# A change to a kernel

A Trainium2 kernel in raw Bass. Each change is traced through the code before it is run; then its result is given, and at the end why.

## The inputs

From the reference program:

~~~python
D_MODEL = 1024
BATCH = 1
SEQ = 256
DEPTH = 1
DEC_BATCH = 8
DEC_SEQ = 1
PAST_LEN = 2048
PAGE_SIZE = 128
N_META = 16
DN_HEADS = 4
DN_DK = 128
DN_DV = 128
DN_QK_W = DN_HEADS * DN_DK
DN_V_W = DN_HEADS * DN_DV
DN_CONV = 4
DN_CHUNK = 64
RW_HEADS = 8
RW_N = 64
RW_W = RW_HEADS * RW_N
RW_W_RANK = 64
RW_A_RANK = 64
RW_G_RANK = 128
PEER_HEADS = 8
PEER_NKEYS = 128
PEER_N = PEER_NKEYS * PEER_NKEYS
PEER_QDIM = 256
PEER_HALF = PEER_QDIM // 2
PEER_TOPK = 16
PEER_BLOCK = 256
NORM_EPS = 1e-6
GN_EPS = 64e-5
N_QKV = 2 * DN_QK_W + DN_V_W
O_Z = N_QKV
O_BETA = O_Z + DN_V_W
O_ALPHA = O_BETA + DN_HEADS
O_RW = O_ALPHA + DN_HEADS
N_RW = 3 * RW_W + RW_W_RANK + RW_A_RANK + RW_G_RANK
O_GATE = O_RW + N_RW
N_IN = O_GATE + 2 * D_MODEL
kernel_name = 'hybrid_deltanet_rwkv7_peer_meta_step'
~~~

The reference program's inputs, by name, type and shape:

~~~text
x_prompt: float32 [1, 256, 1024]
x_sample: float32 [8, 1, 1024]
cache_dn_conv: float32 [1, 8, 3, 1536]
state_dn: float32 [1, 8, 4, 128, 128]
cache_rw_shift: float32 [1, 8, 1, 1792]
state_rw: float32 [1, 8, 8, 64, 64]
meta_tokens: float32 [16, 1024]
ln1: float32 [1, 1024]
w_in: float32 [1, 1024, 5896]
dn_conv_w: float32 [1, 4, 1536]
dn_a_log: float32 [1, 4]
dn_dt_bias: float32 [1, 4]
dn_norm_w: float32 [1, 128]
rw_mu: float32 [1, 1792]
rw_w0: float32 [1, 512]
rw_w2: float32 [1, 64, 512]
rw_a0: float32 [1, 512]
rw_a2: float32 [1, 64, 512]
rw_g2: float32 [1, 128, 512]
rw_k_k: float32 [1, 512]
rw_k_a: float32 [1, 512]
rw_r_k: float32 [1, 8, 64]
rw_gn_w: float32 [1, 512]
rw_gn_b: float32 [1, 512]
w_up_dn: float32 [1, 512, 1024]
w_up_rw: float32 [1, 512, 1024]
w_out: float32 [1, 1024, 1024]
ln2: float32 [1, 1024]
peer_wq: float32 [1, 1024, 2048]
peer_keys: float32 [1, 8, 2, 128, 128]
peer_u: float32 [1, 16384, 1024]
peer_v: float32 [1, 16384, 1024]
ln_f: float32 [1024]
~~~

## The kernel

This version passes the check below. Parts that the changes do not touch are left out, as marked.

~~~python
from contextlib import ExitStack
import concourse.bass as bass
from concourse import mybir
F32 = mybir.dt.float32
U32 = mybir.dt.uint32
ALU = mybir.AluOpType
ACT = mybir.ActivationFunctionType
AX = mybir.AxisListType.X
D = 1024
KT = D // 128
SEQ, META, NS = 256, 16, 8
PAD = 16
TC, NCH = 96, 3
NP = TC * NCH
NC = NP + NS
T0 = PAD + META
NX = NC - T0
DH, DK = 4, 128
RH, RN = 8, 64
NQKV, OZ, OBETA, ORW, NRW = 1536, 1536, 2048, 2056, 1792
OGATE = ORW + NRW
PH, PK, PT = 8, 128, 16
SLOT = 4096
NCAND = 54
PAIRS = [(0, 1, 16), (1, 1, 8), (2, 2, 5), (4, 4, 3), (8, 8, 1)]
LEVELS = 6
EDEC = float(2.718281828459045 ** -0.5)
GELU_C = 0.7978845608028654
NEG = -3.0e38
PAR = [("ln1", 8), ("conv", 48), ("mu", 14), ("w0", 4), ("a0", 4), ("k_k", 4), ("k_a", 4), ("r_k", 4),
       ("gn_w", 4), ("gn_b", 4), ("dn_norm", 1)]
PAR_AT = {name: sum(n for _, n in PAR[:i]) for i, (name, _) in enumerate(PAR)}
PAR_ROWS = sum(n for _, n in PAR)
class Steps:
    def __init__(self, eng, sem, base=0):
        self.eng, self.sem, self.n, self.base = eng, sem, 0, base
    def __call__(self, instruction):
        instruction.then_inc(self.sem, 1)
        self.n += 1
    def sync(self, lag=0):
        if self.n > lag:
            self.eng.wait_ge(self.sem, self.base + self.n - lag)
class Signal:
    def __init__(self, sem, before):
        self.sem, self.before = sem, before
    def at(self, n):
        return self.before + n
def series(sem, *counts):
    return [Signal(sem, sum(counts[:i])) for i in range(len(counts))]
def hybrid_step(nc, x_prompt, x_sample, cache_dn_conv, state_dn, cache_rw_shift, state_rw, meta_tokens, ln1, w_in,
                dn_conv_w, dn_a_log, dn_dt_bias, dn_norm_w, rw_mu, rw_w0, rw_w2, rw_a0, rw_a2, rw_g2, rw_k_k,
                rw_k_a, rw_r_k, rw_gn_w, rw_gn_b, w_up_dn, w_up_rw, w_out, ln2, peer_wq, peer_keys, peer_u,
                peer_v, ln_f, y_prompt, y_sample, p_conv, p_dn, p_shift, p_rw, s_conv, s_dn, s_shift, s_rw):
    with ExitStack() as ctx:
        sb_all = ctx.enter_context(nc.sbuf_tensor("sb_all", [128, 52900], F32))
        bank = [ctx.enter_context(nc.psum_tensor(f"bank{i}", [128, 512], F32)) for i in range(8)]
        def sem(name):
            return ctx.enter_context(nc.semaphore(name))
        def view(at, *shape):
            n = 1
            for s in shape:
                n *= s
            v = sb_all[:, at:at + n]
            if len(shape) == 2:
                v = v.rearrange("p (a b) -> p a b", a=shape[0])
            if len(shape) == 3:
                v = v.rearrange("p (a b c) -> p a b c", a=shape[0], b=shape[1])
            return v
        def psv(b, n, *shape, at=0):
            size = 1
            for s in shape:
                size *= s
            v = bank[b][0:n, at:at + size]
            if len(shape) == 2:
                v = v.rearrange("p (a b) -> p a b", a=shape[0])
            if len(shape) == 3:
                v = v.rearrange("p (a b c) -> p a b c", a=shape[0], b=shape[1])
            return v
        def row(v, n, *shape):
            return v.unsqueeze(len(v.shape)).broadcast_to([n, *shape])
        at = [0]
        def take(n):
            at[0] += n
            return at[0] - n
        W = take(3 * SLOT)
        wslot = [view(W + i * SLOT, KT, 512) for i in range(3)]
        ident = view(take(128), 128)
# ... lines 88 to 114 left out
        XN = take(KT * NC)
        xnT = view(XN, KT, NC)
        A, B, C, E, G, H = take(3588), take(4158), take(4144), take(4736), take(4608), take(2368)
# ... lines 118 to 142 left out
        def gates(n):
            return view(G + 12 * NP + n * NX if n < 4 else A + (n - 4) * NX if n < 12 else G + (n - 12) * NX, NX)
# ... lines 145 to 149 left out
        dec, edec, dst = view(A, 12, TC), view(A + 1152, 12, TC), view(A + 2304, 12, TC)
# ... lines 151 to 158 left out
        S = A + 8 * NX
# ... lines 160 to 167 left out
        def item(name, source, slot, width=512):
            use = sum(1 for i in items if i[2] == slot)
            items.append((name, source, slot, width, use))
        def wcols(w, lo, n):
            return w[0].rearrange("(k p) n -> p k n", p=128)[:, :, lo:lo + n]
# ... lines 173 to 266 left out
        rows_in = sem("rows_in")
        keys_in = sem("keys_in")
        sc_sent = sem("sc_sent")
        y_sent = sem("y_sent")
        pst_t = sem("pst_t")
        svt_t = sem("svt_t")
        gbs_ready = sem("gbs_ready")
# ... lines 274 to 295 left out
        score = sem("score")
        score_used = sem("score_used")
        u_free = sem("u_free")
        v_free = sem("v_free")
        idx_ready = sem("idx_ready")
        topk_step = sem("topk_step")
        cv_ready = sem("cv_ready")
        gexp_ready = sem("gexp_ready")
        gelu_step = sem("gelu_step")
        gelu_in = sem("gelu_in")
        tanh_ready = sem("tanh_ready")
        w_ready = sem("w_ready")
        diag_ready = sem("diag_ready")
        fsq = sem("fsq")
        froot = sem("froot")
        y_ready = sem("y_ready")
# ... lines 312 to 334 left out
        htok = view(T, 3, D)
        xn2 = view(C + 512, 3, D)
# ... lines 337 to 340 left out
        ssc = view(I1, 2048)
        ln2row, lnfrow, xsrep = view(I2, D), view(I2 + D, D), view(I2 + 2 * D, D)
        zero512 = view(I4, 512)
        sc_all = view(E, 17, 256)
        uring = [view(A + j * D, D) for j in range(8)]
        vring = [view(W + j * D, D) for j in range(8)]
        squares = view(G, D)
        diag = view(G + 8 * NX, 8, 128)
        onehot = view(G + 8 * NX + D, PT, NCAND)
        ORDER = (0, 2, 1)
        small = [T + 3072]
        def tiny(*shape):
            n = 1
            for s in shape:
                n *= s
            small[0] += n
            assert small[0] <= T + 4608
            return view(small[0] - n, *shape)
# ... lines 359 to 362 left out
        cv, posf, eidf, ncv0 = tiny(2, PT), tiny(PT), tiny(PT), tiny(2)
        iota = tiny(NCAND)
        gexp, gsum, hdot, wgt = tiny(4, PT), tiny(4, 1), tiny(2, PT), tiny(2, PT)
        g1, g2 = tiny(PT), tiny(PT)
        selh, sel = tiny(8, 8), tiny(8)
        key_i = ctx.enter_context(nc.sbuf_tensor("key_i", [128, 2 * PT], U32))
        pos_i = ctx.enter_context(nc.sbuf_tensor("pos_i", [128, PT], U32))
        idx = ctx.enter_context(nc.sbuf_tensor("idx", [128, 4 * PT], U32))
        def emit_sample_rwkv_in(sp):
            sp.wait_ge(svt_ready.sem, svt_ready.at(6))
            for b in range(NS):
                for half in range(2):
                    p = 64 * half + 8 * b
                    sp.dma_start(svp[p:p + 8].rearrange("p x n -> p (x n)"),
                                 svt[b:b + 1].rearrange("p h x n -> p h (x n)")).then_inc(svp_in, 16)
            sp.wait_ge(svp_in, 16 * 16)
            for half in range(2):
                sp.dma_start(strw[64 * half:64 * half + 64],
                             state_rw[0].rearrange("b h v k -> (b h) v k")[:, 32 * half:32 * half + 32, :]
                             ).then_inc(strw_in, 16)
        def emit_sample_rwkv_out(sp):
            sp.wait_ge(yv_ready, 1)
            sp.wait_ge(dn_r_done, 1)
            for b in range(NS):
                for half in range(2):
                    p = 64 * half + 8 * b
                    sp.dma_start(ytok[b:b + 1].rearrange("p (h n) -> p h n", n=RN)[:, :, 32 * half:32 * half + 32],
                                 yv[p:p + 8]).then_inc(ytok_in, 16)
            for half in range(2):
                sp.dma_start(s_rw[0].rearrange("b h v k -> (b h) v k")[:, 32 * half:32 * half + 32, :],
                             strw[64 * half:64 * half + 64]).then_inc(strw_sent, 16)
        def emit_states_in(sp, heads):
            for h in heads:
                sp.dma_start(st[:, 8 * h:8 * h + 8, :], state_dn[0, :, h].rearrange("b k v -> k b v")).then_inc(st_in, 16)
        def emit_state_outputs(sp):
            sp.wait_ge(dn_s_done, NCH)
            sp.dma_start(p_dn[0, 0].rearrange("h k v -> k h v"),
                         s_dn_p.rearrange("p (h v) -> p h v", h=4)).then_inc(state_sent, 16)
            sp.wait_ge(pst_ready.sem, pst_ready.at(1))
            sp.dma_start(p_rw[0, 0].rearrange("h v k -> v h k"), prwo[0:64]).then_inc(state_sent, 16)
        def emit_x_again(sp):
            for i in range(2):
                sp.dma_start(htok[:, i, :], x_prompt[0, 128 * i:128 * i + 128]).then_inc(x_again, 16)
            sp.dma_start(htok[0:NS, 2, :], x_sample[:, 0]).then_inc(x_again, 16)
        def emit_sample_states(sp):
            for h in range(DH):
                sp.wait_ge(outer_used, 2 * h + 2)
                sp.dma_start(s_dn[0, :, h].rearrange("b k v -> k b v"), st[:, 8 * h:8 * h + 8, :]).then_inc(st_sent, 16)
        def emit_norm_rows(sp):
            sp.wait_ge(branches_ready, 1)
            sp.dma_start(ln2row, ln2.broadcast_to([128, D])).then_inc(rows_in, 16)
            sp.dma_start(lnfrow, ln_f.rearrange("(a d) -> a d", a=1).broadcast_to([128, D])).then_inc(rows_in, 16)
        def emit_peer_io(sp):
            sp.wait_ge(xn2_ready, 3)
            for h in range(PH):
                sp.dma_start(xsrep[NS * h:NS * h + NS], xn2[0:NS, 2, :]).then_inc(sc_sent, 16)
            sp.wait_ge(score_used, 12)
            sp.wait_ge(score_free.sem, score_free.at(1))
            for h in range(PH):
                sp.dma_start(sc_all[NS * h:NS * h + NS, 8, :], ssc[0:NS, 256 * h:256 * h + 256]).then_inc(sc_sent, 16)
            for n, i in enumerate(ORDER):
                sp.wait_ge(y_ready, n + 1)
                sp.dma_start(y_prompt[0, 128 * i:128 * i + 128] if i < 2 else y_sample[:, 0],
                             xn2[0:128 if i < 2 else NS, i, :]).then_inc(y_sent, 16)
            sp.wait_ge(y_sent, 48)
            for s, n in ((out_dma, 16), (shift_sent, 32), (conv_sent, 32), (state_sent, 32), (strw_sent, 32), (st_sent, 64)):
                sp.wait_ge(s, n)
        UNITS, LAG = 17, PT
        NSLOT = UNITS * PT
        PE_SLOTS = NSLOT - 8
        FINAL_AT = (9, 10)
        TILES = ((0, 0, 8 * PT), (2, 8 * PT, 9 * PT), (1, 9 * PT, PE_SLOTS))
        def unit_rows(u):
            return NS * PH if u == 8 else 128
        def gather(pool, ring, landed, table, i):
            u, j = i // PT, i % PT
            n, c = unit_rows(u), PT * (u % 4) + j
            pool.indirect_dma_start(ring[i % 8][0:n], None, table[0],
                                    bass.IndirectOffsetOnAxis(ap=idx[0:n, c:c + 1], axis=0)
                                    ).then_inc(landed[i % 8], 16)
        def sample_rwkv(pool, step):
            g = nc.gpsimd
            pool.wait_ge(svp_in, 16 * 16)
            pool.wait_ge(strw_in, 32)
            def over_v(x):
                return svp[:, x, :].unsqueeze(1).broadcast_to([128, 16, 64])
            def over_k(x):
                return row(x, 128, 16, 64)
            def summed(out):
                n = 32
                while n > 1:
                    step(g.tensor_tensor(prod[:, :, 0:n], prod[:, :, 0:n], prod[:, :, n:2 * n], ALU.add))
                    step.sync()
                    n //= 2
                return g.tensor_tensor(out, prod[:, :, 0], prod[:, :, 1], ALU.add)
            step(g.tensor_copy(vhalf[0:64], svp[0:64, 3, 0:32]))
            step.sync()
            step(g.tensor_copy(vhalf[64:128], svp[64:128, 3, 32:64]))
            step.sync()
            for half in range(2):
                vs = slice(16 * half, 16 * half + 16)
                s_ = strw[:, vs, :]
                step(g.tensor_tensor(prod, s_, over_v(4), ALU.mult))
                step.sync()
                step(g.tensor_tensor(s_, s_, over_v(1), ALU.mult))
                step(summed(sa[:, vs]))
                step.sync()
                step(g.tensor_tensor(prod, over_v(5), over_k(sa[:, vs]), ALU.mult))
                step.sync()
                step(g.tensor_tensor(s_, s_, prod, ALU.subtract))
                step.sync()
                step(g.tensor_tensor(prod, over_v(2), over_k(vhalf[:, vs]), ALU.mult))
                step.sync()
                step(g.tensor_tensor(s_, s_, prod, ALU.add))
                step.sync()
                step(g.tensor_tensor(prod, s_, over_v(0), ALU.mult))
                step.sync()
                ins = summed(yv[:, vs])
                if half == 0:
                    step(ins)
                    step.sync()
            ins.then_inc(yv_ready, 1)
        def pool_peer(pool, step):
            pool.wait_ge(h_used, 6)
            step(nc.gpsimd.iota(iota, [[1, NCAND]], base=0, channel_multiplier=0, allow_small_or_imprecise_dtypes=True))
            step(nc.gpsimd.memset(selh, 0.0))
            step(nc.gpsimd.memset(zero512, 0.0))
            step.sync()
            nc.gpsimd.affine_select(out=selh, in_=selh, pattern=[[-8, 8], [-1, 8]], compare_op=ALU.not_equal, fill=1.0,
                                    base=0, channel_multiplier=1).then_inc(consts, 1)
            for i in range(NSLOT + LAG):
                if i < NSLOT:
                    if i % PT == 0:
                        pool.wait_ge(idx_ready, i // PT + 1)
                    pool.wait_ge(u_free, i + 1)
                    gather(pool, uring, u_in, peer_u, i)
                if i >= LAG:
                    pool.wait_ge(v_free, i - LAG + 1)
                    gather(pool, vring, v_in, peer_v, i - LAG)
        def pe_rest(pe, mm, project):
            pe.wait_ge(rw_s_done, NCH)
# ... lines 504 to 536 left out
            def outer_product(n):
                h, half = n // 2, n % 2
                pe.wait_ge(spread_ready, h + 1)
                if n >= 2:
                    pe.wait_ge(outer_used, n - 1)
                mm(psv(6 + n % 2, 128, 4, 128), stok[0:NS, 1, 128 * h:128 * h + 128],
                   spread[0:NS, 4 * half:4 * half + 4, :]).then_inc(outer, 1)
# ... lines 544 to 586 left out
            for hp in range(4):
                slot = wait_w(pe, f"wq{hp}")
                for q in range(4):
                    n = 4 * hp + q
# ... lines 591 to 596 left out
                if hp == 2:
                    pe.wait_ge(query_ready, 12)
                    pe.sem_inc(v_free, 8)
                pe.wait_ge(query_used.sem, query_used.at(4 * hp + 4))
                for i in range(3):
                    n = 3 * hp + i
                    if n >= 4:
                        pe.wait_ge(score_used, n - 3)
                    rows, cols = (128, slice(128 * i, 128 * i + 128)) if i < 2 else (NS, slice(SEQ, SEQ + NS))
                    for q in range(4):
                        ins = mm(psv(4 + n % 4, rows, 128, at=128 * q), qT[:, hp % 2, q, cols], keysT[:, 4 * hp + q, :])
                    ins.then_inc(score, 1)
            pe.wait_ge(score_used, 12)
            pe.wait_ge(consts, 2)
            for t, first, last in TILES:
                for i in range(first, last):
                    rows, out_rows = (NS * PH, NS) if t == 2 else (128, 128)
                    pe.wait_ge(v_in[i % 8], 16 * (i // 8 + 1))
                    pe.wait_ge(diag_ready, i + 1)
                    for half in range(2):
                        ins = mm(psv(2 * t + half, out_rows, 512), diag[0:rows, i % 8, 0:out_rows],
                                 vring[i % 8][0:rows, 512 * half:512 * half + 512], start=i == first, stop=i == last - 1)
                    ins.then_inc(v_free, 1)
        def act_rest(act, step, fn, evacuate):
            act.wait_ge(pst_t, 1)
# ... lines 622 to 628 left out
            act.wait_ge(osq_sum, 1)
            fn(sdv[:, 6, :], psv(6, 128, 32), ACT.Sqrt, scale=1.0 / DK, bias=eps[:, 0:1]).then_inc(oroot.sem, 1)
            act.wait_ge(tokd_t, 1)
            step(fn(stok[0:NS, 0, :], psv(4, NS, 512)))
# ... lines 633 to 636 left out
            for i, n in enumerate((128, 128, NS)):
                act.wait_ge(h_used, 6)
                fn(scratch[0:n], htok[0:n, i, :], ACT.Square, accum_out=ss[0:n, i:i + 1]).then_inc(hsq, 1)
                act.wait_ge(hsq, i + 1)
                fn(rs[0:n, i:i + 1], ss[0:n, i:i + 1], ACT.Sqrt, scale=1.0 / D, bias=eps[0:n, 0:1]).then_inc(hroot, 1)
            for i, n in enumerate((128, 128, NS)):
                for half in range(2):
# ... lines 644 to 646 left out
            act.wait_ge(consts, 2)
            act.wait_ge(st_sent, 64)
            act.wait_ge(state_sent, 32)
            fn(sc_all[:, 8, :], zero512[:, 0:256]).then_inc(score_free.sem, 1)
            def softmax_exp(u):
                act.wait_ge(cv_ready, u + 1)
                fn(gexp[:, u % 4, :], cv[:, u % 2, :], ACT.Exp, bias=ncv0[:, u % 2:u % 2 + 1],
                   accum_out=gsum[:, u % 4, :]).then_inc(gexp_ready, 1)
            for hp in range(4):
                for q in range(4):
                    n = 4 * hp + q
                    if hp >= 2:
                        act.wait_ge(score, 3 * hp - 3)
                    act.wait_ge(query_ready, n + 1)
                    fn(qT[:, hp % 2, q, :], psv(q, 128, NX)).then_inc(query_used.sem, 1)
                for i in range(3):
                    n = 3 * hp + i
                    act.wait_ge(score, n + 1)
                    if i < 2:
                        dst = sc_all[:, 9 * i + 2 * hp:9 * i + 2 * hp + 2, :].rearrange("p u n -> p (u n)")
                    else:
                        dst = ssc[0:NS, 512 * hp:512 * hp + 512]
                    fn(dst, psv(4 + n % 4, 128 if i < 2 else NS, 512)).then_inc(score_used, 1)
            def final_root(order):
                i = ORDER[order]
                n = 128 if i < 2 else NS
                act.wait_ge(fsq, order + 1)
                step(fn(squares[0:n], htok[0:n, i, :], ACT.Square, accum_out=ss[0:n, i:i + 1]))
                step.sync()
                fn(rs[0:n, i:i + 1], ss[0:n, i:i + 1], ACT.Sqrt, scale=1.0 / D, bias=eps[0:n, 0:1]).then_inc(froot, 1)
            softmax_exp(0)
            softmax_exp(1)
            for u in range(UNITS):
                n = unit_rows(u)
                act.wait_ge(gelu_in, u + 1)
                fn(g2[0:n], g1[0:n], ACT.Tanh, scale=GELU_C).then_inc(tanh_ready, 1)
                act.wait_ge(w_ready, u + 1)
                for j in range(PT):
                    i = PT * u + j
                    if i >= PE_SLOTS:
                        break
                    act.wait_ge(v_free, i + 1)
                    out, src = (diag[:, j % 8, :], ident) if n == 128 else (diag[0:n, j % 8, 0:NS], sel[0:n])
                    fn(out, src, scale=wgt[0:n, u % 2, j:j + 1]).then_inc(diag_ready, 1)
                    if j == 7 and u in FINAL_AT:
                        final_root(FINAL_AT.index(u))
                    if j == 11 and u + 2 < UNITS:
                        softmax_exp(u + 2)
            final_root(2)
        def vec_rest(dve, step, v, tt, ts, stt, pc):
            dve.wait_ge(dn_o, NCH)
            step(v.tensor_copy(gbs[0:NS, 0:4, :], row(gt[0:NS, 3, :], NS, 4, 128)))
# ... lines 699 to 733 left out
            def new_states(n):
                h, half = n // 2, n % 2
                if half == 0:
                    if h > 0:
                        dve.wait_ge(outer, n)
                    tt(spread[0:NS], stok[0:NS, 0, 128 * h:128 * h + 128].unsqueeze(1).broadcast_to([NS, NS, 128]),
                       row(ident[0:NS, 0:NS], NS, NS, 128), ALU.mult).then_inc(spread_ready, 1)
                dve.wait_ge(outer, n + 1)
                for b in range(4):
# ... lines 743 to 759 left out
            for n in range(6):
# ... lines 761 to 766 left out
                h_ = htok[0:rows, i, 512 * half:512 * half + 512]
                tt(h_, h_, psv(n, rows, 512), ALU.add).then_inc(h_used, 1)
            dve.wait_ge(rows_in, 32)
            for i, n in enumerate((128, 128, NS)):
                dve.wait_ge(hroot, i + 1)
                step(v.reciprocal(rs[0:n, i:i + 1], rs[0:n, i:i + 1]))
                step.sync()
                stt(xn2[0:n, i, :], htok[0:n, i, :], rs[0:n, i:i + 1], ln2row[0:n], ALU.mult, ALU.mult).then_inc(xn2_ready, 1)
            dve.wait_ge(consts, 2)
            step(v.tensor_reduce(sel, selh.rearrange("p h b -> p b h"), AX, ALU.add))
            dve.wait_ge(strw_sent, 32)
            dve.sem_inc(u_free, 8)
            dve.wait_ge(score_used, 1)
            NTOP = 31
            def topk(u):
                k = Steps(dve, topk_step, u * NTOP)
                src = sc_all[:, u, :].rearrange("p (x n) -> p x n", x=2)
                h = u if u < 8 else u - 9
                c, q = PT * (u % 4), u % 2
                if u == 8:
                    dve.wait_ge(score_used, 12)
                    dve.wait_ge(sc_sent, 16 * 16)
                else:
                    dve.wait_ge(score_used, 3 * (h // 2) + (1 if u < 8 else 2))
                if u >= 4:
                    dve.wait_ge(v_free, 8 + PT * (u - 3))
                if u >= 2:
                    dve.wait_ge(gexp_ready, u - 1)
# ... lines 795 to 828 left out
                k(v.max_index(pos_i[:, 8:16], cv[:, q, 8:16], candm))
                ts(ncv0[:, q:q + 1], cv[:, q, 0:1], -1.0, None, ALU.mult).then_inc(cv_ready, 1)
                k.sync()
                k(v.tensor_copy(posf, pos_i[:, :]))
# ... lines 833 to 837 left out
                k(v.tensor_reduce(eidf, onehot, AX, ALU.add))
                assert k.n == NTOP, k.n
                k.sync()
                v.tensor_copy(idx[:, c:c + PT], eidf).then_inc(idx_ready, 1)
            NGELU = 5
            def dots(u):
                n = unit_rows(u)
                x = xn2[:, 0, :] if u < 8 else xsrep[0:n] if u == 8 else xn2[:, 1, :]
                for j in range(PT):
                    i = PT * u + j
                    dve.wait_ge(u_in[i % 8], 16 * (i // 8 + 1))
                    v.tensor_tensor_reduce(uring[i % 8][0:n], uring[i % 8][0:n], x, 1.0, 0.0, ALU.mult, ALU.add,
                                           hdot[0:n, u % 2, j:j + 1]).then_inc(u_free, 1)
            def weights(u):
                n, q = unit_rows(u), u % 2
                h = hdot[0:n, q, :]
                a, b = g1[0:n], g2[0:n]
                k = Steps(dve, gelu_step, u * NGELU)
                if u >= 2:
                    dve.wait_ge(diag_ready, PT * (u - 1))
                dve.wait_ge(u_free, PT * u + (PT + 8))
                k(tt(a, h, h, ALU.mult))
                k.sync()
                k(ts(a, a, 0.044715, 1.0, ALU.mult, ALU.add))
                k.sync()
                tt(a, a, h, ALU.mult).then_inc(gelu_in, 1)
                dve.wait_ge(gexp_ready, u + 1)
                k(v.reciprocal(gsum[0:n, u % 4, :], gsum[0:n, u % 4, :]))
                dve.wait_ge(tanh_ready, u + 1)
                k(stt(b, b, 1.0, h, ALU.add, ALU.mult))
                k.sync()
                k(tt(b, b, gexp[0:n, u % 4, :], ALU.mult))
                k.sync()
                ts(wgt[0:n, q, :], b, gsum[0:n, u % 4, :], 0.5, ALU.mult, ALU.mult).then_inc(w_ready, 1)
                assert k.n == NGELU
            def final_sum(order):
                i = ORDER[order]
                n = 128 if i < 2 else NS
                dve.wait_ge(v_free, 8 + TILES[order][2])
                for half in range(2):
                    h_ = htok[0:n, i, 512 * half:512 * half + 512]
                    ins = tt(h_, h_, psv(2 * i + half, n, 512), ALU.add)
                    if half == 0:
                        step(ins)
                ins.then_inc(fsq, 1)
            def final(order):
                i = ORDER[order]
                n = 128 if i < 2 else NS
                dve.wait_ge(froot, order + 1)
                step(v.reciprocal(rs[0:n, i:i + 1], rs[0:n, i:i + 1]))
                step.sync()
                stt(xn2[0:n, i, :], htok[0:n, i, :], rs[0:n, i:i + 1], lnfrow[0:n], ALU.mult, ALU.mult).then_inc(y_ready, 1)
            topk(0)
            topk(1)
            for u in range(UNITS):
                dots(u)
                weights(u)
                if u in FINAL_AT:
                    final_sum(FINAL_AT.index(u))
                if u + 2 < UNITS:
                    topk(u + 2)
                if u in FINAL_AT:
                    final(FINAL_AT.index(u))
            for i in range(PE_SLOTS, NSLOT):
                dve.wait_ge(v_in[i % 8], 16 * (i // 8 + 1))
                dve.wait_ge(w_ready, UNITS)
                step.sync()
                step(stt(htok[:, 1, :], vring[i % 8], wgt[:, (UNITS - 1) % 2, i % PT:i % PT + 1], htok[:, 1, :],
                         ALU.mult, ALU.add))
            step.sync()
            final_sum(2)
            final(2)
        TILE_ROWS = [128, 128, NS + META]
        def ccols(c):
            return slice(c * TC, (c + 1) * TC)
        def wait_w(eng, name):
            _, _, slot, _, use = place[name]
            eng.wait_ge(w_landed[slot], 16 * (use + 1))
            return slot
# ... lines 917 to 924 left out
        FILL = [(name, f) for name in ("g1", "g2") for f in range(4)]
        block = ctx.enter_context(nc.Block())
        @block.sync
        def _(sp):
# ... lines 929 to 934 left out
            for name, n in PAR:
# ... lines 936 to 939 left out
                else:
                    src = srcs[name][0].rearrange("(f p) -> f p", p=128)
                sp.dma_start(parrow[PAR_AT[name]:PAR_AT[name] + n, :], src).then_inc(par_in, 16)
            sp.dma_start(cconv[0:24, :], cache_dn_conv[0].rearrange("b j n -> (b j) n")).then_inc(small_in, 16)
            sp.dma_start(cshift[0:8, :], cache_rw_shift[0, :, 0]).then_inc(small_in, 16)
            for n, (name, src, slot, width, use) in enumerate(items):
# ... lines 946 to 958 left out
                else:
                    dst = wslot[slot][:, :, 0:width]
                sp.dma_start(dst, src).then_inc(w_landed[slot], 16)
                if n == 0:
                    sp.dma_start(lora[0:64, :], rw_w2[0]).then_inc(small_in, 16)
# ... lines 964 to 987 left out
        @block.gpsimd
        def _(pool):
            step = Steps(pool, pool_step)
            for t, v in ((ones, 1.0), (ident, 0.0), (halves, 0.0), (incl, 1.0), (strict, 1.0),
# ... lines 992 to 1029 left out
            step.sync()
            nc.gpsimd.memset(gtmp, 0.0).then_inc(consts, 1)
            sample_rwkv(pool, step)
            pool_peer(pool, step)
        @block.tensor
        def _(pe):
            def mm(out, lhsT, rhs, start=True, stop=True, **kw):
                return nc.tensor.matmul(out, lhsT, rhs, start=start, stop=stop, **kw)
            pe.wait_ge(consts, 1)
            for i, n in enumerate(TILE_ROWS):
# ... lines 1040 to 1046 left out
                if i == 0:
                    pe.wait_ge(par_in, 16 * len(PAR))
                    nc.tensor.transpose(psv(6, 128, PAR_ROWS), parrow[0:PAR_ROWS, :],
                                        ident[0:PAR_ROWS, 0:PAR_ROWS]).then_inc(par_t.sem, 1)
                    pe.wait_ge(small_in, 16 * 8)
                    for f in range(12):
# ... lines 1053 to 1058 left out
            tile = [0]
            def project(name, first=PAD, banks=0, part=(0, 4)):
                slot = wait_w(pe, name)
                for f in range(part[0], min(part[1], place[name][3] // 128)):
                    b = banks + tile[0] % 4
                    if tile[0] >= 4:
                        pe.wait_ge(proj_used, tile[0] - 3)
                    for k in range(KT):
                        ins = mm(psv(b, 128, NC - first), wslot[slot][:, k, f * 128:(f + 1) * 128], xnT[:, k, first:NC],
                                 start=k == 0, stop=k == KT - 1)
                    ins.then_inc(proj_ready, 1)
                    tile[0] += 1
# ... lines 1071 to 1152 left out
            for n in range(6):
# ... lines 1154 to 1158 left out
                ins.then_inc(prw_t.sem, 1)
            def rw_matrix(b, src, g, c, par):
                for s in range(2):
                    f = 2 * g + s
                    rows = slice(64 * par, 64 * par + 64)
                    ins = mm(psv(b, TC, 2, TC, at=2 * TC * s), src[rows, f, ccols(c)], ar[rows, f, :, ccols(c)])
                return ins
# ... lines 1166 to 1239 left out
                def xTm(m):
                    return xT[0:TC, m, :]
# ... lines 1242 to 1310 left out
            def fn(out, in_, func=ACT.Copy, **kw):
                return nc.scalar.activation(out, in_, func, **kw)
# ... lines 1313 to 1326 left out
            def evacuate(dests, func=ACT.Copy, n=NC - PAD, banks=0):
                for d in dests:
                    act.wait_ge(proj_ready, tile[0] + 1)
                    fn(d, psv(banks + tile[0] % 4, 128, n), func).then_inc(proj_used, 1)
                    tile[0] += 1
# ... lines 1332 to 1478 left out
            def pc(name, f=0, n=1):
                return par[:, PAR_AT[name] + f:PAR_AT[name] + f + n]
# ... lines 1481 to 1631 left out
            def pair(base, g, n):
                m = 12 * g + 4 * (n // 2) + n % 2
                return base[0:TC, m:m + 3:2, :]
# ... lines 1635 to 1743 left out
_INS = ["x_prompt", "x_sample", "cache_dn_conv", "state_dn", "cache_rw_shift", "state_rw", "meta_tokens", "ln1", "w_in",
# ... lines 1745 to 1747 left out
_OUTS = [(1, 256, 1024), (8, 1, 1024), (1, 1, 3, 1536), (1, 1, 4, 128, 128), (1, 1, 1, 1792), (1, 1, 8, 64, 64),
         (1, 8, 3, 1536), (1, 8, 4, 128, 128), (1, 8, 1, 1792), (1, 8, 8, 64, 64)]
def kernel(**inputs):
# ... lines 1751 to 1756 left out
    for name in _INS:
        a = _np.ascontiguousarray(inputs[name])
        arrays[f"in_{name}"] = a
        args.append(nc.dram_tensor(f"in_{name}", a.shape, _mybir.dt.from_np(a.dtype), kind="ExternalInput").ap())
    for i, shape in enumerate(_OUTS):
        args.append(nc.dram_tensor(f"out_{i}", shape, _mybir.dt.float32, kind="ExternalOutput").ap())
# ... lines 1763 to 1766 left out
~~~

## The check

Each version is built for the chip and then run in the instruction-level simulator with its race detector on. The run must end, and the outputs must be finite and agree with the reference within bounds. A version can fail by a data race, a semaphore race, a deadlock, NaN or inf, wrong values, a read of memory that it has not written, or a refusal by the build. The simulator fills memory that was never written with NaN and refuses most reads of bytes that still belong to an earlier tile.

## Change 1, to the kernel above

~~~diff
--- before.py
+++ after.py
@@ -53,7 +53,10 @@
                 peer_v, ln_f, y_prompt, y_sample, p_conv, p_dn, p_shift, p_rw, s_conv, s_dn, s_shift, s_rw):
     with ExitStack() as ctx:
         sb_all = ctx.enter_context(nc.sbuf_tensor("sb_all", [128, 52900], F32))
-        bank = [ctx.enter_context(nc.psum_tensor(f"bank{i}", [128, 512], F32)) for i in range(8)]
+        bank = [ctx.enter_context(nc.psum_tensor(f"bank{i}", [128, 512], F32)) for i in range(4)]
+        bank45 = ctx.enter_context(nc.psum_tensor("bank45", [128, 1024], F32))
+        bank67 = ctx.enter_context(nc.psum_tensor("bank67", [128, 1024], F32))
+        bank += [bank45[:, 0:512], bank45[:, 512:1024], bank67[:, 0:512], bank67[:, 512:1024]]
         def sem(name):
             return ctx.enter_context(nc.semaphore(name))
         def view(at, *shape):
@@ -267,6 +270,7 @@
         rows_in = sem("rows_in")
         keys_in = sem("keys_in")
         sc_sent = sem("sc_sent")
+        xs_sent = sem("xs_sent")
         y_sent = sem("y_sent")
         pst_t = sem("pst_t")
         svt_t = sem("svt_t")
@@ -301,6 +305,8 @@
         topk_step = sem("topk_step")
         cv_ready = sem("cv_ready")
         gexp_ready = sem("gexp_ready")
+        x_ready = sem("x_ready")
+        v_added = sem("v_added")
         gelu_step = sem("gelu_step")
         gelu_in = sem("gelu_in")
         tanh_ready = sem("tanh_ready")
@@ -347,7 +353,6 @@
         squares = view(G, D)
         diag = view(G + 8 * NX, 8, 128)
         onehot = view(G + 8 * NX + D, PT, NCAND)
-        ORDER = (0, 2, 1)
         small = [T + 3072]
         def tiny(*shape):
             n = 1
@@ -364,7 +369,7 @@
         iota = tiny(NCAND)
         gexp, gsum, hdot, wgt = tiny(4, PT), tiny(4, 1), tiny(2, PT), tiny(2, PT)
         g1, g2 = tiny(PT), tiny(PT)
-        selh, sel = tiny(8, 8), tiny(8)
+        selh, sel = tiny(16, 8), tiny(8)
         key_i = ctx.enter_context(nc.sbuf_tensor("key_i", [128, 2 * PT], U32))
         pos_i = ctx.enter_context(nc.sbuf_tensor("pos_i", [128, PT], U32))
         idx = ctx.enter_context(nc.sbuf_tensor("idx", [128, 4 * PT], U32))
@@ -414,32 +419,32 @@
             sp.dma_start(lnfrow, ln_f.rearrange("(a d) -> a d", a=1).broadcast_to([128, D])).then_inc(rows_in, 16)
         def emit_peer_io(sp):
             sp.wait_ge(xn2_ready, 3)
-            for h in range(PH):
-                sp.dma_start(xsrep[NS * h:NS * h + NS], xn2[0:NS, 2, :]).then_inc(sc_sent, 16)
+            for h in range(2 * PH):
+                sp.dma_start(xsrep[NS * h:NS * h + NS], xn2[0:NS, 2, :]).then_inc(xs_sent, 16)
             sp.wait_ge(score_used, 12)
             sp.wait_ge(score_free.sem, score_free.at(1))
-            for h in range(PH):
-                sp.dma_start(sc_all[NS * h:NS * h + NS, 8, :], ssc[0:NS, 256 * h:256 * h + 256]).then_inc(sc_sent, 16)
-            for n, i in enumerate(ORDER):
-                sp.wait_ge(y_ready, n + 1)
+            for h in range(2 * PH):
+                sp.dma_start(sc_all[NS * h:NS * h + NS, 16, :], ssc[0:NS, 256 * (h % PH):256 * (h % PH) + 256]
+                             ).then_inc(sc_sent, 16)
+            for i in range(3):
+                sp.wait_ge(y_ready, i + 1)
                 sp.dma_start(y_prompt[0, 128 * i:128 * i + 128] if i < 2 else y_sample[:, 0],
                              xn2[0:128 if i < 2 else NS, i, :]).then_inc(y_sent, 16)
             sp.wait_ge(y_sent, 48)
             for s, n in ((out_dma, 16), (shift_sent, 32), (conv_sent, 32), (state_sent, 32), (strw_sent, 32), (st_sent, 64)):
                 sp.wait_ge(s, n)
         UNITS, LAG = 17, PT
-        NSLOT = UNITS * PT
-        PE_SLOTS = NSLOT - 8
-        FINAL_AT = (9, 10)
-        TILES = ((0, 0, 8 * PT), (2, 8 * PT, 9 * PT), (1, 9 * PT, PE_SLOTS))
-        def unit_rows(u):
-            return NS * PH if u == 8 else 128
+        NSLOT = 16 * PT + PT // 2
+        BY_DVE = range(15 * PT + 8, 16 * PT)
+        TILES = ((0, 8 * PT), (8 * PT, 15 * PT + 8), (16 * PT, NSLOT))
+        def unit_slots(u):
+            return PT if u < 16 else PT // 2
+        def weighed(i):
+            return i - sum(k < i for k in BY_DVE)
         def gather(pool, ring, landed, table, i):
-            u, j = i // PT, i % PT
-            n, c = unit_rows(u), PT * (u % 4) + j
-            pool.indirect_dma_start(ring[i % 8][0:n], None, table[0],
-                                    bass.IndirectOffsetOnAxis(ap=idx[0:n, c:c + 1], axis=0)
-                                    ).then_inc(landed[i % 8], 16)
+            c = PT * (i // PT % 4) + i % PT
+            pool.indirect_dma_start(ring[i % 8], None, table[0],
+                                    bass.IndirectOffsetOnAxis(ap=idx[:, c:c + 1], axis=0)).then_inc(landed[i % 8], 16)
         def sample_rwkv(pool, step):
             g = nc.gpsimd
             pool.wait_ge(svp_in, 16 * 16)
@@ -488,7 +493,7 @@
             step(nc.gpsimd.memset(selh, 0.0))
             step(nc.gpsimd.memset(zero512, 0.0))
             step.sync()
-            nc.gpsimd.affine_select(out=selh, in_=selh, pattern=[[-8, 8], [-1, 8]], compare_op=ALU.not_equal, fill=1.0,
+            nc.gpsimd.affine_select(out=selh, in_=selh, pattern=[[-8, 16], [-1, 8]], compare_op=ALU.not_equal, fill=1.0,
                                     base=0, channel_multiplier=1).then_inc(consts, 1)
             for i in range(NSLOT + LAG):
                 if i < NSLOT:
@@ -497,7 +502,10 @@
                     pool.wait_ge(u_free, i + 1)
                     gather(pool, uring, u_in, peer_u, i)
                 if i >= LAG:
-                    pool.wait_ge(v_free, i - LAG + 1)
+                    if i - LAG - 8 in BY_DVE:
+                        pool.wait_ge(v_added, i - LAG - 8 - BY_DVE[0] + 1)
+                    else:
+                        pool.wait_ge(v_free, weighed(i - LAG - 8) + 9 if i - LAG >= 8 else 8)
                     gather(pool, vring, v_in, peer_v, i - LAG)
         def pe_rest(pe, mm, project):
             pe.wait_ge(rw_s_done, NCH)
@@ -608,14 +616,16 @@
                     ins.then_inc(score, 1)
             pe.wait_ge(score_used, 12)
             pe.wait_ge(consts, 2)
-            for t, first, last in TILES:
+            for t, (first, last) in enumerate(TILES):
+                out, rows = (0, NS) if t == 2 else (2 * t, 128)
+                if t == 2:
+                    pe.wait_ge(fsq, 1)
                 for i in range(first, last):
-                    rows, out_rows = (NS * PH, NS) if t == 2 else (128, 128)
                     pe.wait_ge(v_in[i % 8], 16 * (i // 8 + 1))
-                    pe.wait_ge(diag_ready, i + 1)
+                    pe.wait_ge(diag_ready, weighed(i) + 1)
                     for half in range(2):
-                        ins = mm(psv(2 * t + half, out_rows, 512), diag[0:rows, i % 8, 0:out_rows],
-                                 vring[i % 8][0:rows, 512 * half:512 * half + 512], start=i == first, stop=i == last - 1)
+                        ins = mm(psv(out + half, rows, 512), diag[:, i % 8, 0:rows],
+                                 vring[i % 8][:, 512 * half:512 * half + 512], start=i == first, stop=i == last - 1)
                     ins.then_inc(v_free, 1)
         def act_rest(act, step, fn, evacuate):
             act.wait_ge(pst_t, 1)
@@ -647,7 +657,7 @@
             act.wait_ge(consts, 2)
             act.wait_ge(st_sent, 64)
             act.wait_ge(state_sent, 32)
-            fn(sc_all[:, 8, :], zero512[:, 0:256]).then_inc(score_free.sem, 1)
+            fn(sc_all[:, 16, :], zero512[:, 0:256]).then_inc(score_free.sem, 1)
             def softmax_exp(u):
                 act.wait_ge(cv_ready, u + 1)
                 fn(gexp[:, u % 4, :], cv[:, u % 2, :], ACT.Exp, bias=ncv0[:, u % 2:u % 2 + 1],
@@ -663,35 +673,45 @@
                     n = 3 * hp + i
                     act.wait_ge(score, n + 1)
                     if i < 2:
-                        dst = sc_all[:, 9 * i + 2 * hp:9 * i + 2 * hp + 2, :].rearrange("p u n -> p (u n)")
+                        dst = sc_all[:, 8 * i + 2 * hp:8 * i + 2 * hp + 2, :].rearrange("p u n -> p (u n)")
                     else:
                         dst = ssc[0:NS, 512 * hp:512 * hp + 512]
                     fn(dst, psv(4 + n % 4, 128 if i < 2 else NS, 512)).then_inc(score_used, 1)
-            def final_root(order):
-                i = ORDER[order]
+            def final_root(i):
                 n = 128 if i < 2 else NS
-                act.wait_ge(fsq, order + 1)
+                act.wait_ge(fsq, i + 1)
                 step(fn(squares[0:n], htok[0:n, i, :], ACT.Square, accum_out=ss[0:n, i:i + 1]))
                 step.sync()
                 fn(rs[0:n, i:i + 1], ss[0:n, i:i + 1], ACT.Sqrt, scale=1.0 / D, bias=eps[0:n, 0:1]).then_inc(froot, 1)
+            def place_x(b, src):
+                for half in range(2):
+                    fn(psv(b + half, 128, 512), src[:, 512 * half:512 * half + 512]).then_inc(x_ready, 1)
+            act.wait_ge(score, 12)
+            act.wait_ge(score_used, 12)
+            place_x(6, xn2[:, 0, :])
             softmax_exp(0)
             softmax_exp(1)
+            place_x(4, xn2[:, 1, :])
             for u in range(UNITS):
-                n = unit_rows(u)
                 act.wait_ge(gelu_in, u + 1)
-                fn(g2[0:n], g1[0:n], ACT.Tanh, scale=GELU_C).then_inc(tanh_ready, 1)
+                fn(g2, g1, ACT.Tanh, scale=GELU_C).then_inc(tanh_ready, 1)
                 act.wait_ge(w_ready, u + 1)
-                for j in range(PT):
+                for j in range(unit_slots(u)):
                     i = PT * u + j
-                    if i >= PE_SLOTS:
-                        break
-                    act.wait_ge(v_free, i + 1)
-                    out, src = (diag[:, j % 8, :], ident) if n == 128 else (diag[0:n, j % 8, 0:NS], sel[0:n])
-                    fn(out, src, scale=wgt[0:n, u % 2, j:j + 1]).then_inc(diag_ready, 1)
-                    if j == 7 and u in FINAL_AT:
-                        final_root(FINAL_AT.index(u))
+                    if i not in BY_DVE:
+                        if i >= 8:
+                            act.wait_ge(v_free, weighed(i) + 1)
+                        out, src = (diag[:, j % 8, :], ident) if u < 16 else (diag[:, j % 8, 0:NS], sel)
+                        fn(out, src, scale=wgt[:, u % 2, j:j + 1]).then_inc(diag_ready, 1)
+                    if j == 1 and u == 9:
+                        final_root(0)
+                    if j == 3 and u == 9:
+                        act.wait_ge(xs_sent, 16 * 16)
+                        act.wait_ge(u_free, 8 + 8 * PT)
+                        place_x(6, xsrep)
                     if j == 11 and u + 2 < UNITS:
                         softmax_exp(u + 2)
+            final_root(1)
             final_root(2)
         def vec_rest(dve, step, v, tt, ts, stt, pc):
             dve.wait_ge(dn_o, NCH)
@@ -781,13 +801,11 @@
             def topk(u):
                 k = Steps(dve, topk_step, u * NTOP)
                 src = sc_all[:, u, :].rearrange("p (x n) -> p x n", x=2)
-                h = u if u < 8 else u - 9
                 c, q = PT * (u % 4), u % 2
-                if u == 8:
-                    dve.wait_ge(score_used, 12)
+                if u == 16:
                     dve.wait_ge(sc_sent, 16 * 16)
                 else:
-                    dve.wait_ge(score_used, 3 * (h // 2) + (1 if u < 8 else 2))
+                    dve.wait_ge(score_used, 3 * (u % 8 // 2) + 1 + u // 8)
                 if u >= 4:
                     dve.wait_ge(v_free, 8 + PT * (u - 3))
                 if u >= 2:
@@ -838,52 +856,60 @@
                 k(v.tensor_reduce(eidf, onehot, AX, ALU.add))
                 assert k.n == NTOP, k.n
                 k.sync()
-                v.tensor_copy(idx[:, c:c + PT], eidf).then_inc(idx_ready, 1)
+                if u < 16:
+                    v.tensor_copy(idx[:, c:c + PT], eidf).then_inc(idx_ready, 1)
+                else:
+                    step(v.tensor_copy(idx[0:64, c:c + 8], eidf[0:64, 0:8]))
+                    step.sync()
+                    v.tensor_copy(idx[64:128, c:c + 8], eidf[64:128, 8:16]).then_inc(idx_ready, 1)
             NGELU = 5
             def dots(u):
-                n = unit_rows(u)
-                x = xn2[:, 0, :] if u < 8 else xsrep[0:n] if u == 8 else xn2[:, 1, :]
-                for j in range(PT):
+                x = bank45[:, :] if 8 <= u < 16 else bank67[:, :]
+                if u in (0, 8, 16):
+                    dve.wait_ge(x_ready, 2 + u // 4)
+                for j in range(unit_slots(u)):
                     i = PT * u + j
                     dve.wait_ge(u_in[i % 8], 16 * (i // 8 + 1))
-                    v.tensor_tensor_reduce(uring[i % 8][0:n], uring[i % 8][0:n], x, 1.0, 0.0, ALU.mult, ALU.add,
-                                           hdot[0:n, u % 2, j:j + 1]).then_inc(u_free, 1)
+                    v.tensor_tensor_reduce(uring[i % 8], uring[i % 8], x, 1.0, 0.0, ALU.mult, ALU.add,
+                                           hdot[:, u % 2, j:j + 1]).then_inc(u_free, 1)
             def weights(u):
-                n, q = unit_rows(u), u % 2
-                h = hdot[0:n, q, :]
-                a, b = g1[0:n], g2[0:n]
+                m, q = unit_slots(u), u % 2
+                h, a, b = hdot[:, q, 0:m], g1[:, 0:m], g2[:, 0:m]
                 k = Steps(dve, gelu_step, u * NGELU)
                 if u >= 2:
-                    dve.wait_ge(diag_ready, PT * (u - 1))
-                dve.wait_ge(u_free, PT * u + (PT + 8))
+                    dve.wait_ge(diag_ready, weighed(PT * (u - 1)))
+                dve.wait_ge(u_free, 8 + PT * u + m)
                 k(tt(a, h, h, ALU.mult))
                 k.sync()
                 k(ts(a, a, 0.044715, 1.0, ALU.mult, ALU.add))
                 k.sync()
                 tt(a, a, h, ALU.mult).then_inc(gelu_in, 1)
                 dve.wait_ge(gexp_ready, u + 1)
-                k(v.reciprocal(gsum[0:n, u % 4, :], gsum[0:n, u % 4, :]))
+                k(v.reciprocal(gsum[:, u % 4, :], gsum[:, u % 4, :]))
                 dve.wait_ge(tanh_ready, u + 1)
                 k(stt(b, b, 1.0, h, ALU.add, ALU.mult))
                 k.sync()
-                k(tt(b, b, gexp[0:n, u % 4, :], ALU.mult))
+                if u < 16:
+                    k(tt(b, b, gexp[:, u % 4, :], ALU.mult))
+                else:
+                    step(tt(b[0:64], b[0:64], gexp[0:64, u % 4, 0:8], ALU.mult))
+                    step.sync()
+                    k(tt(b[64:128], b[64:128], gexp[64:128, u % 4, 8:16], ALU.mult))
                 k.sync()
-                ts(wgt[0:n, q, :], b, gsum[0:n, u % 4, :], 0.5, ALU.mult, ALU.mult).then_inc(w_ready, 1)
+                ts(wgt[:, q, 0:m], b, gsum[:, u % 4, :], 0.5, ALU.mult, ALU.mult).then_inc(w_ready, 1)
                 assert k.n == NGELU
-            def final_sum(order):
-                i = ORDER[order]
-                n = 128 if i < 2 else NS
-                dve.wait_ge(v_free, 8 + TILES[order][2])
+            def final_sum(i):
+                n, b = (128, 2 * i) if i < 2 else (NS, 0)
+                dve.wait_ge(v_free, 8 + weighed(TILES[i][1]))
                 for half in range(2):
                     h_ = htok[0:n, i, 512 * half:512 * half + 512]
-                    ins = tt(h_, h_, psv(2 * i + half, n, 512), ALU.add)
+                    ins = tt(h_, h_, psv(b + half, n, 512), ALU.add)
                     if half == 0:
                         step(ins)
                 ins.then_inc(fsq, 1)
-            def final(order):
-                i = ORDER[order]
+            def final(i):
                 n = 128 if i < 2 else NS
-                dve.wait_ge(froot, order + 1)
+                dve.wait_ge(froot, i + 1)
                 step(v.reciprocal(rs[0:n, i:i + 1], rs[0:n, i:i + 1]))
                 step.sync()
                 stt(xn2[0:n, i, :], htok[0:n, i, :], rs[0:n, i:i + 1], lnfrow[0:n], ALU.mult, ALU.mult).then_inc(y_ready, 1)
@@ -892,19 +918,22 @@
             for u in range(UNITS):
                 dots(u)
                 weights(u)
-                if u in FINAL_AT:
-                    final_sum(FINAL_AT.index(u))
+                if u == 9:
+                    final_sum(0)
                 if u + 2 < UNITS:
                     topk(u + 2)
-                if u in FINAL_AT:
-                    final(FINAL_AT.index(u))
-            for i in range(PE_SLOTS, NSLOT):
+                if u == 9:
+                    final(0)
+            for i in BY_DVE:
                 dve.wait_ge(v_in[i % 8], 16 * (i // 8 + 1))
-                dve.wait_ge(w_ready, UNITS)
-                step.sync()
-                step(stt(htok[:, 1, :], vring[i % 8], wgt[:, (UNITS - 1) % 2, i % PT:i % PT + 1], htok[:, 1, :],
-                         ALU.mult, ALU.add))
-            step.sync()
+                dve.wait_ge(w_ready, 16)
+                if i > BY_DVE[0]:
+                    dve.wait_ge(v_added, i - BY_DVE[0])
+                stt(htok[:, 1, :], vring[i % 8], wgt[:, 1, i % PT:i % PT + 1], htok[:, 1, :],
+                    ALU.mult, ALU.add).then_inc(v_added, 1)
+            dve.wait_ge(v_added, len(BY_DVE))
+            final_sum(1)
+            final(1)
             final_sum(2)
             final(2)
         TILE_ROWS = [128, 128, NS + META]
~~~

### Trace

1. Diff inventory.
- Banks 4-7 become halves of `bank45` and `bank67`, each [128, 1024].
- New semaphores are `xs_sent`, `x_ready` and `v_added`. `ORDER` goes, and `selh` becomes 16x8.
- SP sends 16 xsrep DMAs on `xs_sent` and 16 score DMAs into unit 16 on `sc_sent`; outputs go in order 0, 1, 2.
- `NSLOT` = 264 and `BY_DVE` = 248..255. `TILES` = 0-128, 128-248, 256-264. Gathers use all 128 partitions.
- Pool's V waits, PE's output banks and `fsq` wait, and ACT's diag waits, `place_x` and `final_root` placement all change.
- DVE: topk waits, a split idx copy, dots reading PSUM, a split weights step, and a new tail order.

2. Banks. Four single banks plus two double ones give 8 x 2 KiB. Later code slices `bank[b][0:n, at:at+size]`, which also works on an access pattern. `tensor_tensor_reduce` takes `uring` from SBUF and one 1024-wide input from PSUM. The Trainium skill's PSUM page allows VectorE at most one PSUM tensor input, and its advanced page lets one instruction read several banks. ACT writes these banks as fp32, a legal 4-byte write.

3. Do the X copies overwrite live scores? Scores used `psv(4 + n % 4)`, the last in bank 7. ACT waits `score` 12 and `score_used` 12 before `place_x(6, xn2[:, 0, :])`. That covers PE writes and ACT's own reads. Then `place_x(4, ...)` fills banks 4 and 5, last read by ACT too.

4. `x_ready` values: the copies bring it to 2, 4 and 6. `dots` waits `2 + u // 4`: 2 at u=0, 4 at u=8, 6 at u=16. The third copy overwrites banks 6 and 7 after `u_free` 8+128 = 136, meaning slots 0..127 have been dotted. DVE then reads bank45 for units 8..15. PE writes banks 0-3 only, so no bank has two engines at once.

5. Can a final stt overwrite xn2 before its copies are read? `final(0)` follows `x_ready` 2, `final(1)` follows 4. Row 2 is read by the xsrep DMAs; ACT waits `xs_sent` 256 before the third copy, and DVE waits `x_ready` 6 before `final(2)`. Each overwrite has its reader behind a wait.

6. Score layout. ACT writes units `8*i + 2*hp`, so 0..15. topk(8) waits 0+1+1 = 2 and topk(15) waits 9+1+1 = 11, the increments for n=1 and n=10. Unit 16 is cleared, then all 128 partitions are filled by 16 DMAs of 8 rows, 256 in total on `sc_sent`, which now carries nothing else. The clear moves to E+4096, earlier than this range was written before; it still follows `consts` 2, `st_sent` 64 and `state_sent` 32. The full layout of E is left out, so no fault can be named there.

7. Unit 16 values. Partition 8h+b, h = 0..15, holds sample b. `idx[0:64, c:c+8]` takes top entries 0..7 and is synced; `idx[64:128, c:c+8]` takes 8..15. The gexp products use the same halves, and gsum covers all 16 on each partition. selh's pattern with 16 heads gives one at p = 8h+b, so sel picks b = p % 8. Diag is [128, 8], and matmul sums both halves and all heads. Tanh covers g1 columns 8..15, which hold unit 15's finished values; nothing uses the result. `NGELU` still counts 5, since the extra product goes to `step`. topk's `NTOP` is unaffected for the same reason.

8. V ring. Slots 0..7 wait `v_free` 8, PE's `sem_inc`. Slot 8 waits weighed(0)+9 = 9, slot 0 consumed. Slot 136 waits 137. Slot 255 waits weighed(247)+9 = 256. Slots 256..263 wait `v_added` 1..8, each the stt of slot 248..255. `v_in[0]` reaches 512 for slot 248; the next increment is issued only after its stt, so DVE's wait cannot be met by slot 256. PE later waits 528.

9. Diag ring. i < 8 lost its wait; did that protect anything in G? `score` 12 comes after PE's `sem_inc` at hp 2, so the same point has passed. i=8 waits 9. i=256 waits 249, that is slot 240, the last user of diag 0 because 248 goes to DVE. i=263 waits 256, slot 247.

10. Wgt and idx reuse. weights(16) waits `diag_ready` weighed(240) = 240, so unit 14 has been read before wgt[:, 0] changes. BY_DVE reads wgt[:, 1], untouched after `w_ready` 16. topk(16) waits `v_free` 216: slots through 207, unit 12, which owned the same idx columns.

11. Is there a cycle at unit 9? ACT stops at j=1 for `fsq` 1. DVE gives it after weights(9), which needs the tanh already issued, and `v_free` 136. Slots up to 127 have their diag. V gather 127 sits at Pool trip 143, needing `u_free` 144, dot 135, done. ACT's own slot 145 needs slot 137, trip 153, `u_free` 154, dot 145, done in dots(9). topk(11) needs `v_free` 136 and `gexp_ready` 10, ahead of ACT's stop. Then `froot` 1 releases `final(0)`.

12. Is there a cycle in the tail? dots(16) needs U gather 263, preceded by V gather 246, which needs slot 238 consumed; its diag comes from ACT unit 14. ACT u=16 needs slots only to 247. V gathers 248..255 need PE through 247. DVE runs eight stts chained on `v_added`, then `final_sum(1)` at `v_free` 256. `final_root(1)` follows ACT's loop, which never needs tile 2. PE's tile 2 needs `v_added` through Pool, `diag_ready` 249..256 and `fsq` 1; `final_sum(2)` waits 8+256 = 264. Every edge points backward.

13. Banks 0 and 1 are reused for tile 2. PE's `fsq` 1 is carried by the second-half add of `final_sum(0)`, behind the first on DVE's strict FIFO. The start flag on slot 256 restarts accumulation. Tile 1 in banks 2 and 3 is complete when DVE reads it.

14. tiny space: printed items sum to 66+54+132+32+136 = 420 of 1536 words, 64 more than before. Lines 359-362 are left out, so the total cannot be formed.

15. Parts of topk, act_rest and pe_rest are omitted; the verdict uses printed lines. No fault found. Riskiest access: the overwrite of banks 6 and 7 with xsrep, closed by `act.wait_ge(u_free, 8 + 8 * PT)` and `x_ready` 6. The version is expected to pass, with residual risk in the unseen layout.

Verdict before the run: it passes the check (chance of passing: 86 in 100).

### Result

The version passed the check. It also gave the right result on a Trainium2 chip.

## Why change 1 passed

A near version failed with a semaphore race:

~~~text
SemaphoreRace: Activation (I-7016) waits for semaphore $185 sc_sent >= 256, which can be met by SP (I-186) (incremented it to 16), SP (I-187) (incremented it to 32), SP (I-188) (incremented it to 48), SP (I-189) (incremented it to 64), SP (I-190) (incremented it to 80), SP (I-191) (incremented it to 96), SP (I-192) (incremented it to 112), SP (I-193) (incremented it to 128), SP (I-194) (incremented it to 144), SP (I-195) (incremented it to 160), SP (I-196) (incremented it to 176), SP (I-197) (incremented it to 192), SP (I-198) (incremented it to 208), SP (I-199) (incremented it to 224), SP (I-200) (incremented it to 240), SP (I-201) (incremented it to 256) and also by SP (I-204) (incremented [cut]
~~~

From that version to this one:

~~~diff
--- before.py
+++ after.py
@@ -271,4 +271,5 @@
         keys_in = sem("keys_in")
         sc_sent = sem("sc_sent")
+        xs_sent = sem("xs_sent")
         y_sent = sem("y_sent")
         pst_t = sem("pst_t")
@@ -420,5 +421,5 @@
             sp.wait_ge(xn2_ready, 3)
             for h in range(2 * PH):
-                sp.dma_start(xsrep[NS * h:NS * h + NS], xn2[0:NS, 2, :]).then_inc(sc_sent, 16)
+                sp.dma_start(xsrep[NS * h:NS * h + NS], xn2[0:NS, 2, :]).then_inc(xs_sent, 16)
             sp.wait_ge(score_used, 12)
             sp.wait_ge(score_free.sem, score_free.at(1))
@@ -706,5 +707,5 @@
                         final_root(0)
                     if j == 3 and u == 9:
-                        act.wait_ge(sc_sent, 16 * 16)
+                        act.wait_ge(xs_sent, 16 * 16)
                         act.wait_ge(u_free, 8 + 8 * PT)
                         place_x(6, xsrep)
@@ -803,5 +804,5 @@
                 c, q = PT * (u % 4), u % 2
                 if u == 16:
-                    dve.wait_ge(sc_sent, 16 * 32)
+                    dve.wait_ge(sc_sent, 16 * 16)
                 else:
                     dve.wait_ge(score_used, 3 * (u % 8 // 2) + 1 + u // 8)
~~~

The easiest break was completion counting for two batches of sixteen DMAs. SP sends the `xsrep` rows, then waits `score_used` 12 and `score_free`, neither of which shows that those rows have landed, and sends the `sc_all[..., 16, :]` rows. The near version raised `sc_sent` for both. ACT's wait for 256 meant "all `xsrep` rows", but score-row increments could supply part of it. The message names this: `sc_sent >= 256` can be met by SP I-186 to I-201 and also by I-204. Matching the first group to `xsrep` and I-204 to a score row is likely, from the order in `emit_peer_io`.

Here `xs_sent` is raised only by the 16 `xsrep` DMAs, so `act.wait_ge(xs_sent, 16 * 16)` needs all of them before `place_x(6, xsrep)`. `sc_sent` carries only the 16 score rows, so topk(16) waits for 256 where it waited for 512. That older wait was the full total and thus sound.

The rule, which fits the message, is for DMAs in flight on one semaphore: an increment that a wait does not count must be ordered after that wait or after the increments that it counts. The Trainium skill's DMA page supports it: DMAs in flight on one semaphore can fill each other's count. The near version's behaviour on a chip is not run; by unit 9 the rows have probably landed.

The trace in hindsight. Step 6 decided one side: `sc_sent` "now carries nothing else", so 256 is its full total. Step 5 used `xs_sent` 256 but did not argue that only the `xsrep` DMAs raise it, and step 15 named the bank overwrite as riskiest without that wait. The split was therefore counted but never recognised as the main protection. Steps 6 and 14 left the layout of E and the `tiny` total open because of left-out lines; the pass settles both for this check. These sums recount correctly: `v_free` 256 for V slot 255, `diag_ready` 240 for weights(16), `x_ready` 2, 4 and 6.

To carry over. When a change adds a wait on a DMA semaphore at less than its final total, list every DMA that raises it and check that later ones are ordered after that wait or after the increments that it counts; otherwise give each batch its own semaphore and recount every wait.
